# A change to a kernel

A Trainium2 kernel in raw Bass. Each change is traced through the code before it is run; then its result is given, and at the end why.

## The inputs

From the reference program:

~~~python
D_MODEL = 1024
BATCH = 1
SEQ = 256
DEPTH = 4
CHUNK = 64
N_MIXERS = 3
HEAD_DIM = 64
N_HEADS = D_MODEL // HEAD_DIM
D_FF = -(-8 * D_MODEL // (3 * 256)) * 256
RMS_EPS = 1e-6
ROPE_THETA = 10000.0
RW_DECAY_LORA = max(32, int(round(1.8 * D_MODEL ** 0.5 / 32)) * 32)
RW_AAA_LORA = max(32, int(round(1.8 * D_MODEL ** 0.5 / 32)) * 32)
RW_MV_LORA = max(32, int(round(1.3 * D_MODEL ** 0.5 / 32)) * 32)
RW_GATE_LORA = max(32, int(round(0.6 * D_MODEL ** 0.8 / 32)) * 32)
RW_GN_EPS = HEAD_DIM * 1e-5
SB_QBLOCK = 128
DS_TOPK_MAX = 256
DS_IDX_HEADS = 8
DS_IDX_DIM = 64
DS_QBLOCK = CHUNK
DS_IN_WIDTH = 3 * D_MODEL + DS_IDX_HEADS * DS_IDX_DIM + DS_IDX_DIM + DS_IDX_HEADS
N_RWKV = (DEPTH + 2) // 3
N_SB = (DEPTH + 1) // 3
N_DSA = DEPTH // 3
DEPTH_2 = 2
GRID_W = 64
CTX_LEN = 256
EPS = 1e-6
N_MOD = 9
D_FF_2 = 2816
CONV_A_W = 256
CONV_A_K = 3
SGU_W = 256
SGU_GROUPS = 4
SGU_GROUP_W = SGU_W // SGU_GROUPS
CHUNK_2 = 128
DA_HEADS = 4
DA_HEAD_DIM = 64
CONF_W = 256
def setup_inputs(seed=0):
    out = dict(first_inputs(seed))
    for name, value in second_inputs(seed + 1).items():
        if name != "x":
            out[name + "_2"] = value
    return out
def setup_inputs(seed=0):
    import zlib
    import numpy as np
    out = dict(_drawn_inputs(seed))
    spreads = {}
    factors = {'norm_mix': 3.098,
     'norm_ffn': 3.861,
     'rw_w1': 8.0,
     'rw_w2': 8.0,
     'rw_a0': 3.478,
     'rw_v0': 8.0,
     'rw_v1': 3.573,
     'rw_v2': 3.525,
     'rw_k_k': 5.325,
     'rw_k_a': 3.224,
     'rw_ln_w': 7.197,
     'rw_ln_b': 7.513,
     'ds_q_norm': 8.0,
     'ds_k_norm': 8.0,
     'norm_g_2': 4.588,
     'sgu_b_2': 56.1,
     'lam_p_2': 3.077,
     'subln_g_2': 200.0,
     'conf_db_2': 64.0,
     'conf_ln_g_2': 200.0,
     'conf_ln_b_2': 200.0,
     'final_g_2': 23.686}
    for name, (base, spread) in spreads.items():
        noise = np.random.default_rng([zlib.crc32(name.encode()), seed]).standard_normal(out[name].shape)
        drawn = base * np.exp(spread * noise) if base else spread * noise
        out[name] = jnp.asarray(drawn.astype(out[name].dtype))
    for name, factor in factors.items():
        out[name] = (out[name] * factor).astype(out[name].dtype)
    return out
~~~

## The kernel

This version passes the check below. Parts that the changes do not touch are left out, as marked.

~~~python
from contextlib import ExitStack, contextmanager
import numpy as np
import concourse.bass as bass
import concourse.mybir as mybir
F32 = mybir.dt.float32
F32R = mybir.dt.float32r
ACT = mybir.ActivationFunctionType
ALU = mybir.AluOpType
AX_X = mybir.AxisListType.X
P = 128
S = 256
TT = S // P
D = 1024
C = D // P
# ... lines 15 to 21 left out
L_W, L_A, L_G, L_V = 64, 64, 160, 32
# ... lines 23 to 26 left out
DECAY = float(np.exp(np.float64(-0.5)))
# ... lines 28 to 30 left out
RING = 4
KPAN = 8
D2 = 2
N_MOD = 9
# ... lines 35 to 53 left out
    def at(self, eng, sem):
        return self.seen.get((sem, name_of(eng)), 0)
    def start(self, eng, sem, value):
        self.seen[sem, name_of(eng)] = value
    def after(self, eng, sem, n=1):
        have = self.at(eng, sem) + n
        self.start(eng, sem, have)
        if (sem, name_of(eng)) in self.turns:
            i, per = self.turns[sem, name_of(eng)]
            assert have > 0
            return i * per + have
        return have if have > 0 else None
# ... lines 66 to 72 left out
        for sem, k in per.items():
# ... lines 74 to 93 left out
    return Projection(name, C, [(w, 0, 0, 1, 0, operand)], by_chunk=True)
def pair(name, w_a, col_a, kc_a, w_b, col_b, kc_b, n_out, operand_a, operand_b):
    return Projection(name, n_out // P, [(w_a, col_a, 0, kc_a, 0, operand_a), (w_b, col_b, 0, kc_b, 1, operand_b)])
def constants():
# ... lines 98 to 100 left out
    parts = {}
# ... lines 102 to 139 left out
    at, cols, n = {}, [], 0
    for name, a in parts.items():
        a = np.asarray(a, np.float32)
        at[name] = (n, a.shape[1])
# ... lines 144 to 147 left out
    rows, at, n = [], {}, 0
# ... lines 149 to 151 left out
        at[name] = n
# ... lines 153 to 156 left out
    rows, at, n = [], {}, 0
    for name, k in (("conv_a_w_2", CA_K * D2), ("conf_dw_2", CF_K * D2), ("conf_db_2", D2),
                    ("conf_ln_g_2", D2), ("conf_ln_b_2", D2)):
        at[name] = n
# ... lines 161 to 163 left out
def build(nc, a, out, CONST_AT):
    VEC_ROWS, VAT, NV = vector_rows()
    VEC2_ROWS, V2AT, NV2 = vector_rows_256()
    ADA_N = 512
    ADA_ROWS = D // RING
    ADA_GROUPS = N_MOD * D // ADA_N
    ADA_FIRST = ADA_GROUPS - 4 * NCH
    ADA_SETS = 3
    with ExitStack() as ctx:
        place = [-(-nc.sbuf_base // 64) * 64]
        def sb(name, cols, dt=F32, at=None):
            off = place[0] if at is None else at
            t = nc.alloc_sbuf_tensor_at(name, [P, cols], dt, offset=off)
            if at is None:
                place[0] += -(-cols * 4 // 64) * 64
            return t
        def sem(name):
            return ctx.enter_context(nc.semaphore(name))
        def v3(t, n=S):
            return t[:, :].rearrange("p (c t) -> p c t", t=n)
        SLOT = KPAN * P
        AW = S + 64
# ... lines 186 to 192 left out
        a_at = place[0]
        AH, AL = sb("AH", C * AW, F32R), sb("AL", C * S, F32R)
        VEC = sb("VEC", C * AW, at=a_at)
# ... lines 196 to 207 left out
        W = []
# ... lines 209 to 216 left out
        VF = sb("VF", C * S)
        l_at = place[0]
# ... lines 219 to 225 left out
        def const(name):
            o, n = CONST_AT[name]
            return cst[:, o:o + n]
        VEC_v, VEC2_v = v3(VEC, AW)[:, :, AW - NV:AW], v3(VEC2, NV2)
        def vec(name, row, c):
            return VEC_v[:, c, VAT[name] + row:VAT[name] + row + 1]
        def vec_b(name, row):
            return VEC_v[:, :, VAT[name] + row:VAT[name] + row + 1].to_broadcast([P, C, S])
        counts = Counts()
        after, repeat = counts.after, counts.repeat
        const_landed = sem("const_landed")
        rows_landed = sem("rows_landed")
        x_rows_landed = sem("x_rows_landed")
        rows2_landed = sem("rows2_landed")
        const_rest_landed = sem("const_rest_landed")
# ... lines 241 to 246 stand in the diff
        ada_landed = [sem(f"ada_landed{i}") for i in range((ADA_SETS - 1) * RING)]
        hi_ready = sem("hi_ready")
        lo_ready = sem("lo_ready")
        panels_done = sem("panels_done")
        bank_free = sem("bank_free")
# ... lines 252 to 266 left out
        dve_step = sem("dve_step")
        act_step = sem("act_step")
        out_landed = sem("out_landed")
        head_in = sem("head_in")
        head_sums = sem("head_sums")
        head_taken = sem("head_taken")
        root_ready = sem("root_ready")
        lora_in = sem("lora_in")
        lora_mid = sem("lora_mid")
        lora_act = sem("lora_act")
        lora_out = sem("lora_out")
        lora_taken = sem("lora_taken")
# ... lines 279 to 282 left out
        exp_ready = sem("exp_ready")
# ... lines 284 to 364 left out
        for layer in range(DEPTH):
# ... lines 366 to 414 left out
        def steps_of(eng, g, per, step, peel=False, last_straight=False):
            full = g.steps // g.body
            first = 1 if peel or any(counts.at(eng, x) < 0 for x in per) else 0
# ... lines 418 to 429 left out
        def load_panel(sp, g, s, slot, k=0):
# ... lines 431 to 434 left out
            src = w[k0 * P:(k0 + nk) * P, bass.ds(s * g.width + col, g.width)].rearrange("(c p) m -> p c m", p=P)
# ... lines 436 to 444 left out
        def sp_direct(sp, name):
# ... lines 446 to 449 left out
            for rnd in range(ADA_GROUPS):
                if rnd == 1:
                    sp.wait_ge(panels_done, before)
                for j in range(RING):
# ... lines 454 to 459 left out
                    src = w[quarter * ADA_ROWS:(quarter + 1) * ADA_ROWS, group * ADA_N:(group + 1) * ADA_N]
# ... lines 461 to 492 left out
        def act_panels(act, name, work=None, by_hand=False, then=None):
            g = G[name]
            x_next, own = NORM_AFTER.get(name, (None, False))
            split_for = SPLIT_AFTER.get(name)
            at = order.index(g)
            following = order[at + 1] if at + 1 < len(order) else None
            def step(s, j):
                for k in range(g.pps):
                    act.wait_ge(panels_done, after(act, panels_done))
                    if work:
                        work(s, j, k)
                    q = j * g.pps + k + RING
                    if isinstance(s, int) and s * g.pps + k + RING >= g.n_panels:
                        if following and not following.direct:
                            act_round(act, following, s * g.pps + k + RING - g.n_panels)
                    else:
                        act_round(act, g, q)
                    if then:
                        then(s, j, k)
                if split_for:
                    if s > 0:
                        act.wait_ge(bank_free, g.t0 + s)
                    act_high_parts(act, split_for, chunks_until(FFN[split_for].after_own, s))
                if x_next is not None and isinstance(s, int):
                    if own and s > squared[0]:
                        act.wait_ge(bank_free, g.t0 + s)
                    act_squares(act, x_next, s if own else min(C, squared[0] + 2))
            if by_hand:
                return lambda s: step(s, s % g.body)
            n = g.body * g.pps
            per = {panels_done: n, **{r: 16 * n // RING for r in raw_landed}}
            if work:
                per |= work.per
            if then:
                per |= then.per
            steps_of(act, g, per, step, peel=then is not None, last_straight=True)
# ... lines 529 to 594 left out
        def pe_panels(pe, name, fills=1, by_hand=False, chunked=False, chunk_ready=operand_ready, after_first=None):
# ... lines 596 to 603 left out
            def tokens_step(s, j):
                for k, (_, _, k0, nk, _, (oh, ol)) in enumerate(g.panels):
                    slot = (g.p0 + j * g.pps + k) % RING
                    pe.wait_ge(lo_ready, after(pe, lo_ready))
                    for tt in range(TT):
                        if k == 0:
                            free_bank()
                        ps = bank[(g.t0 + j * g.tiles + tt) % RING][:, 0:g.width]
# ... lines 612 to 618 left out
            def step(s, j):
# ... lines 620 to 622 left out
                for k, (_, _, k0, nk, tile, (oh, ol)) in enumerate(g.panels):
                    slot = (g.p0 + j * g.pps + k) % RING
                    ps = bank[(g.t0 + j * g.tiles + tile) % RING]
# ... lines 626 to 645 left out
        def dve_tiles(dve, name, take, per=None, by_hand=False):
            g = G[name]
            def step(s, j):
                dve.wait_ge(panels_done, after(dve, panels_done, g.pps))
                take(s, j, [bank[(g.t0 + j * g.tiles + t) % RING] for t in range(g.tiles)])
            if by_hand:
                return lambda s: step(s, s % g.body)
            steps_of(dve, g, {panels_done: g.body * g.pps, **{k: v * g.body for k, v in (per or {}).items()}}, step)
            dve.wait_ge(bank_free, tiles_of(name))
        def take_copy(dve, dst, scale=None):
            def take(s, j, banks):
                o = dst[:, bass.ds(s * S, S)]
                if scale is None:
                    dve.tensor_copy(o, banks[0][:, 0:S]).then_inc(bank_free, 1)
                else:
                    dve.tensor_scalar(o, banks[0][:, 0:S], scale, None, ALU.mult).then_inc(bank_free, 1)
            return take
# ... lines 663 to 676 left out
        def split(dve, src, dst=None):
            hi, lo = dst or A
            n = src.shape[1] // S
            src = src[:, :].rearrange("p (c t) -> p c t", t=S)
            dve.tensor_copy(hi[:, 0:n], src).then_inc(dve_step, 1)
            dve.wait_ge(dve_step, after(dve, dve_step))
            dve.tensor_tensor(lo[:, 0:n], src, hi[:, 0:n], ALU.subtract).then_inc(operand_ready, 1)
            dve.wait_ge(operand_ready, after(dve, operand_ready))
        def act_norm(act, x, h=None, shift=None):
# ... lines 686 to 688 left out
            act.activation(STD[:, :], bank[4][:, 0:S], ACT.Sqrt, bias=eps[:, 0:1], scale=1.0 / D).then_inc(std_ready, 1)
            if h is None:
                return
            for c in range(C):
                o, i = AH_v[:, c, 0:S], h[:, c * S:(c + 1) * S]
                act.wait_ge(h_ready, after(act, h_ready))
                if shift:
                    act.activation(o, i, ACT.Identity, bias=shift(c)).then_inc(hi_part, 1)
                else:
                    act.activation(o, i, ACT.Copy).then_inc(hi_part, 1)
# ... lines 699 to 730 left out
        def tiles_of(name):
            return G[name].t0 + G[name].n_tiles
# ... lines 733 to 738 left out
        def act_ffn(act, name):
# ... lines 740 to 742 left out
            def gate(s, j, k):
                if k == 0 and isinstance(s, int) and s == 0:
                    act.wait_ge(sums_ready, after(act, sums_ready))
                    act.activation(STD[:, :], bank[4][:, 0:S], ACT.Sqrt, bias=eps[:, 0:1], scale=1.0 / D).then_inc(std_ready, 1)
# ... lines 747 to 763 left out
        def pe_ffn_down(pe, name, by_hand=False):
            return pe_panels(pe, f"{name}.down", chunked=True, chunk_ready=hidden_ready, by_hand=by_hand)
        def dve_ffn(dve, name):
# ... lines 767 to 775 left out
            def step(s, j):
# ... lines 777 to 783 left out
                if f.shift is not None:
                    dve.tensor_reduce(offset[:, 2:3], banks[1][:, S:S + 2], AX_X, ALU.add)
# ... lines 786 to 790 left out
                else:
                    op = dve.scalar_tensor_tensor(hidden, up, offset[:, 2:3], silu[b][:, :], ALU.add, ALU.mult)
# ... lines 793 to 796 left out
                dve.wait_ge(dve_step, after(dve, dve_step))
                dve.tensor_tensor(HL[:, o], hidden, HH[:, o], ALU.subtract).then_inc(hidden_ready, 1)
                dve.wait_ge(hidden_ready, after(dve, hidden_ready))
# ... lines 800 to 807 stand in the diff
                if c % 2 or c == chunks - 1:
                    mm.then_inc(head_sums, 1)
        def dve_heads(dve, take, chunks=C, first=4):
            for c in range(0, chunks, 2):
                dve.wait_ge(head_sums, after(dve, head_sums))
                n = min(2, chunks - c) * S
                op = take(slice(c * S, c * S + n), bank[first + c // 2][:, 0:n])
            return op
        def act_inverse_root(act, t):
            act.activation(t, t, ACT.Ln).then_inc(act_step, 1)
# ... lines 818 to 824 stand in the diff
        Q4 = 512
        N_, GBQ, GCP, GCQ = (CTX[:, k * Q4:(k + 1) * Q4] for k in range(4))
        L_, VT, BT, CT = (W[7][:, k * Q4:(k + 1) * Q4] for k in range(4))
        work = [sb(f"scan{k}", Q4, at=l_at + k * Q4 * 4) for k in range(7)]
        IY, IX, IT, LOFF, RHS, SOL, STATE = (t[:, :] for t in work)
        KK_MIN = 1e-24
        HALF = [slice(h * Q4 // 2, (h + 1) * Q4 // 2) for h in range(2)]
        INV_BANKS = [(bank[0], bank[1], bank[2]), (bank[3], bank[4], bank[6])]
        OUT_BANKS, STATE_BANKS = (bank[5], bank[4]), (bank[2], bank[6])
        ADA_BANK = bank[7]
# ... lines 835 to 841 stand in the diff
        def lora_parts(layer):
            parts = [("w", RW_XB, lw1, L_W), ("a", RW_XB, la1, L_A)]
            if layer:
                parts.append(("v", RW_XA, lv1, L_V))
            return parts + [("g", RW_XB, lg1, L_G)]
        def sp_lora(sp, j):
# ... lines 848 to 853 left out
            sp.dma_start(lgv2[0:32, :], a["rw_g2"][j][P:L_G, :]).then_inc(lora_landed, 16)
            if j:
                sp.dma_start(lv1[:, :].rearrange("p (c m) -> p c m", m=L_V),
# ... lines 857 to 862 stand in the diff
                pe.wait_ge(lora_taken, after(pe, lora_taken, 4))
            base = {"w": 0, "a": 64, "v": 32, "g": 0}[name]
            m = min(n, P)
            w3 = w1[:, :].rearrange("p (c m) -> p c m", m=n)
            for c in range(C):
                mm = pe.matmul(bank[4][base:base + m, 0:S], w3[:, c, 0:m], x[:, c * S:(c + 1) * S],
                               start=c == 0, stop=c == C - 1)
            if n > P:
                for c in range(C):
# ... lines 872 to 878 stand in the diff
                o, cols = bank[4 + t % 4][:, 0:S], slice(t * P, (t + 1) * P)
                if name == "w":
                    mm = pe.matmul(o, lwa2[0:64, cols], lora_wa[0:64, :], start=True, stop=True)
                elif name == "a":
                    mm = pe.matmul(o, lwa2[64:128, cols], lora_wa[64:128, :], start=True, stop=True)
                elif name == "v":
                    mm = pe.matmul(o, lgv2[32:64, cols], lora_gv[32:64, :], start=True, stop=True)
                else:
                    pe.matmul(o, lg2[:, cols], lora_g[:, :], start=True, stop=False)
# ... lines 888 to 893 stand in the diff
                op = act.activation(lora_wa[0:64, :], bank[4][0:64, 0:S], ACT.Tanh)
            elif name == "a":
                op = act.activation(lora_wa[64:128, :], bank[4][64:128, 0:S], ACT.Copy)
            elif name == "v":
                op = act.activation(lora_gv[32:64, :], bank[4][32:64, 0:S], ACT.Copy)
            else:
# ... lines 900 to 905 stand in the diff
                o, i = dst[:, t * S:(t + 1) * S], bank[4 + t % 4][:, 0:S]
                if name == "g":
                    op = act.activation(o, i, ACT.Copy)
                else:
                    b = vec("rw_v0", 0, t) if name == "v" else vec(f"rw_{name}0", j, t)
                    op = act.activation(o, i, ACT.Sigmoid, bias=b)
                op.then_inc(lora_taken, 1)
# ... lines 913 to 918 left out
        def act_entry(act, layer):
            if layer:
# ... lines 921 to 923 left out
                act.activation(STD[:, :], bank[4][:, 0:S], ACT.Sqrt, bias=eps[:, 0:1], scale=1.0 / D).then_inc(std_ready, 1)
            tile = act_panels(act, f"rw{layer}.r", by_hand=True)
            def high(c):
                act.wait_ge(mixed_ready, after(act, mixed_ready))
                act.activation(AH_v[:, c, 0:S], rw_mixed(c), ACT.Copy).then_inc(hi_part, 1)
            for c in range(C):
# ... lines 930 to 932 left out
                act.activation(RW_H[:, c * S:(c + 1) * S], rw_h(c), ACT.Copy).then_inc(h_copied, 1)
# ... lines 934 to 940 left out
        def pe_entry(pe, layer):
# ... lines 942 to 948 left out
            for k in range(C):
# ... lines 950 to 952 left out
                for t in range(C):
                    ps = bank[t // 2][:, (t % 2) * S:(t % 2 + 1) * S]
# ... lines 955 to 959 left out
        def dve_entry(dve, layer):
# ... lines 961 to 970 left out
            for i in range(C + 2):
# ... lines 972 to 976 left out
                if 1 <= i <= C:
# ... lines 978 to 980 left out
                    dve.tensor_tensor(RW_D[:, o + 1:o + S], rw_h(c)[:, 0:S - 1], RW_H[:, o + 1:o + S],
                                      ALU.subtract).then_inc(dve_step, 1)
# ... lines 983 to 985 left out
                    dve.scalar_tensor_tensor(rw_mixed(c), RW_D[:, o:o + S], vec("rw_mix", 2 * layer, c), rw_h(c),
                                             ALU.mult, ALU.add).then_inc(mixed_ready, 1)
                if i >= 2:
                    c = i - 2
                    dve.wait_ge(hi_part, after(dve, hi_part))
                    dve.tensor_tensor(AL_v[:, c, :], rw_mixed(c), AH_v[:, c, 0:S], ALU.subtract).then_inc(operand_ready, 1)
            dve.wait_ge(mixed_ready, after(dve, mixed_ready, 2))
            dve.wait_ge(operand_ready, after(dve, operand_ready, 2))
        def dve_take_r(dve, layer):
            dve.wait_ge(panels_done, after(dve, panels_done, C))
            for b in range(RING):
                dve.tensor_copy(RW_R[:, b * 2 * S:(b + 1) * 2 * S], bank[b][:, :]).then_inc(bank_free, 2)
            dve.wait_ge(bank_free, tiles_of(f"rw{layer}.r"))
        def act_rwkv(act, layer):
            j = layer // 3
            parts = lora_parts(layer)
            act_entry(act, layer)
            if layer == 0:
                act_cond(act)
# ... lines 1005 to 1020 stand in the diff
                    act.activation(t, bank[5 + k % 2][:, :], ACT.Copy).then_inc(turned_taken, 1)
                act.wait_ge(rhs_ready, after(act, rhs_ready))
                act.activation(RHS, bank[3][:, :], ACT.Copy).then_inc(rhs_taken, 1)
                for lv in range(1, 6):
                    for h, banks in zip(HALF, INV_BANKS):
                        act.wait_ge(inv_half, after(act, inv_half))
                        act.activation(IT[:, h], banks[0][:, h], ACT.Copy).then_inc(inv_half_taken, 1)
                act_ada_rows(act, ADA_BANK, 4)
                for h, banks in zip(HALF, INV_BANKS):
                    act.wait_ge(sol_ready, after(act, sol_ready))
                    act.activation(SOL[:, h], banks[0][:, h], ACT.Copy, scale=-1.0).then_inc(sol_taken, 1)
                act_ada_place(act, layer // 3, ADA_BANK, ADA_FIRST + 4 * ch, 4)
            out_panels = G[f"rw{layer}.out"]
            for slot in range(RING):
                counts.start(act, raw_landed[slot], 16 * out_panels.p0 // RING)
                act_round(act, out_panels, slot)
            act.wait_ge(head_taken, after(act, head_taken))
            act_inverse_root(act, RW_Y[:, :])
            act_panels(act, f"rw{layer}.out")
        def pe_ada_half(pe, rnd, half, ps):
            for j in range(RING):
                group, quarter = ada_panel_of(rnd, j)
                row = group if group < ADA_FIRST else (group - ADA_FIRST) % RING
# ... lines 1044 to 1057 left out
        def act_ada_rows(act, ps, groups):
            act.wait_ge(direct_used, after(act, direct_used, RING * groups))
            act.activation(ada_tok[0:32 * groups, :], ps[0:32 * groups, :], ACT.Copy).then_inc(ada_rows, 1)
# ... lines 1061 to 1067 left out
        def pe_ada_start(pe, layer):
            for slot in range(RING):
                counts.start(pe, raw_landed[slot], 16 * G[f"ada{layer // 3}"].p0 // RING)
            pe.wait_ge(bank_free, tiles_of(f"rw{layer}.v"))
# ... lines 1072 to 1075 left out
        def pe_scan(pe, layer):
            V = rw_values(layer)
# ... lines 1078 to 1158 left out
        def pe_rwkv(pe, layer):
            parts = lora_parts(layer)
            pe_entry(pe, layer)
            if layer == 0:
                pe_small_tables(pe)
            pe.wait_ge(lora_landed, after(pe, lora_landed, 16 * (9 if layer else 7)))
# ... lines 1165 to 1179 stand in the diff
            pe_panels(pe, f"rw{layer}.out")
        def dve_scan(dve, layer):
            def masked(dst, src, mask):
                return dve.tensor_tensor(dst.rearrange("p (c t) -> p c t", t=DH), src.rearrange("p (c t) -> p c t", t=DH),
                                         const(mask).unsqueeze(1).to_broadcast([P, dst.shape[1] // DH, DH]), ALU.mult)
            def eye_minus(t):
                v = t.rearrange("p (c t) -> p c t", t=DH)
                return dve.scalar_tensor_tensor(v, v, -1.0, const("eye64").unsqueeze(1).to_broadcast([P, C, DH]),
                                                ALU.mult, ALU.add)
            wend = WEND[:, :].rearrange("p (c n) -> p c n", n=NCH)
            for ch in range(NCH):
# ... lines 1191 to 1212 left out
                for k, h in enumerate(HALF):
                    dve.wait_ge(chunk_out, after(dve, chunk_out))
                    cs = slice(k * C // 2, (k + 1) * C // 2)
# ... lines 1216 to 1219 left out
                    src = STATE_BANKS[k][:, h]
                    if ch:
                        dve.tensor_tensor(STATE[:, h], STATE[:, h], src, ALU.add).then_inc(dve_step, 1)
                        dve.wait_ge(dve_step, after(dve, dve_step))
                        src = STATE[:, h]
                    dve.tensor_tensor(STATE[:, h].rearrange("p (c t) -> p c t", t=DH), src.rearrange("p (c t) -> p c t", t=DH),
                                      wend[:, cs, ch:ch + 1].to_broadcast([P, C // 2, DH]), ALU.mult).then_inc(state_ready, 1)
                    dve.wait_ge(state_ready, after(dve, state_ready))
            y.then_inc(head_in, 1)
            dve.wait_ge(head_in, after(dve, head_in))
        def dve_rwkv(dve, layer):
            j = layer // 3
            V = rw_values(layer)
            dve_entry(dve, layer)
            def mixed(k, dst):
                for c in range(C):
                    cs = slice(c * S, (c + 1) * S)
# ... lines 1237 to 1239 left out
            mixed(3, RW_XB).then_inc(lora_in, 1)
            dve.wait_ge(lora_in, after(dve, lora_in))
            mixed(1, RW_XA).then_inc(dve_step, 1)
# ... lines 1243 to 1246 left out
            split(dve, RW_XA)
            dve.wait_ge(lora_mid, after(dve, lora_mid))
            mixed(4, RW_XB).then_inc(lora_in, 1)
            dve.wait_ge(lora_in, after(dve, lora_in))
            op = mixed(2, RW_XA)
            if layer:
                op.then_inc(lora_in, 1)
                dve.wait_ge(lora_in, after(dve, lora_in))
            else:
                op.then_inc(dve_step, 1)
                dve.wait_ge(dve_step, after(dve, dve_step))
# ... lines 1258 to 1311 stand in the diff
            dve_scan(dve, layer)
            y, yc = RW_Y, RW_P
            dve_heads(dve, lambda s, ps: dve.scalar_tensor_tensor(
                yc[:, s], ps, -1.0 / DH, y[:, s], ALU.mult, ALU.add)).then_inc(dve_step, 1)
            dve.wait_ge(dve_step, after(dve, dve_step))
            dve.tensor_tensor(b[:, :], yc[:, :], yc[:, :], ALU.mult).then_inc(head_in, 1)
            dve.wait_ge(head_in, after(dve, head_in))
            dve_heads(dve, lambda s, ps: dve.tensor_scalar(y[:, s], ps, 1.0 / DH, GN_EPS, ALU.mult, ALU.add)).then_inc(head_taken, 1)
            dve.wait_ge(head_taken, after(dve, head_taken))
# ... lines 1321 to 1323 left out
            dve.wait_ge(lora_taken, after(dve, lora_taken, 8))
            for c in range(C):
                cs = slice(c * S, (c + 1) * S)
                op = dve.scalar_tensor_tensor(yc[:, cs], yc[:, cs], vec("rw_ln_w", j, c), RW_BONUS[:, cs], ALU.mult, ALU.add)
            op.then_inc(dve_step, 1)
            dve.wait_ge(dve_step, after(dve, dve_step))
            for c in range(C):
                cs = slice(c * S, (c + 1) * S)
# ... lines 1332 to 1341 left out
        SB_N = SB_AT[TT]
# ... lines 1343 to 1347 left out
        SB_BANK = (4, 5, 2, 3)
        def head_rows(hd):
            return slice(DH * (hd % 2), DH * (hd % 2) + DH), hd // 2
        def pe_sb(pe):
# ... lines 1352 to 1354 left out
            pe.wait_ge(bank_free, tiles_of("sb.v"))
# ... lines 1356 to 1404 left out
        def act_sb(act):
# ... lines 1406 to 1409 left out
            def softplus(pair_):
# ... lines 1411 to 1413 left out
                for hd in pair_:
                    act.wait_ge(act_step, after(act, act_step))
                    act.activation(SB_SP[hd % 4], SB_SP[hd % 4], ACT.Exp, scale=-1.0).then_inc(act_step, 1)
                for hd in pair_:
                    act.wait_ge(act_step, after(act, act_step))
                    act.activation(SB_SP[hd % 4], SB_SP[hd % 4], ACT.Ln, bias=1.0).then_inc(exps_ready, 1)
            softplus(pairs[0])
            for g, pair_ in enumerate(pairs):
                if g + 1 < len(pairs):
                    softplus(pairs[g + 1])
                for hd in pair_:
                    act.wait_ge(logit_ready, after(act, logit_ready))
                    act.activation(SB_LOG[hd % 8], SB_LOG[hd % 8], ACT.Exp).then_inc(att_raw, 1)
# ... lines 1427 to 1429 left out
        def dve_sb(dve, layer):
# ... lines 1431 to 1434 left out
            def masked(hd):
                b = hd % 4
                dve.wait_ge(exps_ready, after(dve, exps_ready))
                ps = bank[SB_BANK[b]][:, 0:SB_N]
# ... lines 1439 to 1769 left out
        def sp_setup(sp):
            sp.dma_start(cst[:, 0:IDENT], a["const"][:, 0:IDENT]).then_inc(const_landed, 16)
# ... lines 1772 to 1784 left out
        def sp_const_rest(sp):
            sp.dma_start(cst[:, IDENT:], a["const"][:, IDENT:]).then_inc(const_rest_landed, 16)
        N_TABLES = len(VEC2_ROWS) + 7
        def pe_turn_in(pe, src, quarters=((0, 0), (1, 1), (2, 2), (3, 3))):
# ... lines 1789 to 1806 left out
        def pe_small_tables(pe):
# ... lines 1808 to 1810 left out
            pe.transpose(bank[5][:, 2 * NV2:2 * NV2 + 12], ROWS3[0:12, :], const("ident")[0:12, 0:12]).then_inc(vec_turned, 1)
# ... lines 1812 to 1818 left out
        def dve_setup(dve):
# ... lines 1820 to 1833 left out
            dve.tensor_copy(VEC_v, bank[6][:, 0:C * NV].rearrange("p (c n) -> p c n", n=NV)).then_inc(vec_ready, 1)
# ... lines 1835 to 1840 left out
        def act_setup(act):
# ... lines 1842 to 1848 left out
            act.activation(X_SUMS, X_SUMS, ACT.Sqrt, bias=eps[:, 0:1], scale=1.0 / D).then_inc(std_ready, 1)
        def pe_turn_out(pe, src):
            pe.wait_ge(turn_in, after(pe, turn_in))
            for k in range(4):
                tt, half = k // 2, k % 2
                for q in range(4):
                    c = half * 4 + q
                    mm = pe.transpose(bank[k][:, q * P:(q + 1) * P], src[:, c * S + tt * P:c * S + (tt + 1) * P], const("ident"))
# ... lines 1857 to 1865 left out
                sp.dma_start(out[0, tt * P:(tt + 1) * P, :], OUTROWS[:, tt * D:(tt + 1) * D]).then_inc(out_landed, 16)
            sp.wait_ge(out_landed, after(sp, out_landed, 16 * TT))
        STREAM = {"x": X, "c": CTX}
# ... lines 1869 to 1875 stand in the diff
            for n, name in enumerate(("c_2", "c_ctx_2")):
                op = act.activation(cond[:, :].rearrange("p (c n) -> p c n", n=32)[:, :, n:n + 1],
                                    VEC_v[:, :, VAT[name]:VAT[name] + 1], ACT.Silu)
            op.then_inc(cond_ready, 1)
        def act_lambda(act):
            act.wait_ge(lam_sums, after(act, lam_sums))
            act.activation(LAM[:, 0:2], bank[6][:, 0:2], ACT.Exp).then_inc(lam_exp, 1)
        def pe_lambda(pe):
            pe.wait_ge(lam_in, after(pe, lam_in))
            pe.matmul(bank[6][:, 0:2], const("headones"), LAM[:, 2:4], start=True, stop=True).then_inc(lam_sums, 1)
        def dve_lambda_in(dve, l):
            v = VEC3[:, 2 + 4 * l:6 + 4 * l].rearrange("p (a b) -> p a b", b=2)
            dve.tensor_tensor(LAM[:, 2:4], v[:, :, 0], v[:, :, 1], ALU.mult).then_inc(lam_in, 1)
            dve.wait_ge(lam_in, after(dve, lam_in))
        def dve_lambda_out(dve, l):
            dve.wait_ge(lam_exp, after(dve, lam_exp))
            dve.tensor_tensor(LAM[:, 4:5], LAM[:, 1:2], LAM[:, 0:1], ALU.subtract).then_inc(dve_step, 1)
            dve.wait_ge(dve_step, after(dve, dve_step))
            dve.tensor_scalar(LAM[:, 5:6], LAM[:, 4:5], -lam_init[l], None, ALU.add).then_inc(dve_step, 1)
            dve.wait_ge(dve_step, after(dve, dve_step))
        def dve_modulation(dve, l):
            dve.wait_ge(ada_ready, (1 + NCH) * (l + 1))
            b4 = both[l][:, :].rearrange("p (n c s) -> p n c s", c=C, s=2)
            row = VAT["b_ada_2"] + l * N_MOD
            bias = VEC_v[:, :, row:row + N_MOD].rearrange("p c n -> p n c")
            for k, s in enumerate("xc"):
                m = MOD[l, s]
                dve.tensor_tensor(m.rearrange("p (n c) -> p n c", c=C), b4[:, :, :, k], bias, ALU.add).then_inc(dve_step, 1)
                dve.wait_ge(dve_step, after(dve, dve_step))
                for n in range(3):
                    g = VAT["norm_g_2"] + 3 * l + n
                    dve.scalar_tensor_tensor(
                        GAIN[l, s][:, n * C:(n + 1) * C], m[:, (3 * n + 1) * C:(3 * n + 2) * C], 1.0,
                        VEC_v[:, :, g], ALU.add, ALU.mult).then_inc(dve_step, 1)
# ... lines 1910 to 1922 left out
        for layer in range(DEPTH):
# ... lines 1924 to 1992 left out
        def pe_total(pe, src, chunks=2):
# ... lines 1994 to 2022 left out
        def pe_diff(pe, s):
            parts = keys_of(s)
# ... lines 2025 to 2052 left out
        def act_diff(act, s):
            nk = S * len(keys_of(s))
            def powers(u):
                b = u % 2
                act.wait_ge(da_max, after(act, da_max))
                for m in range(2):
                    op = act.activation(DP[b][m][:, 0:nk], bank[4 + m][:, 0:nk], ACT.Exp, scale=DA_D ** -0.5,
                                        bias=da_top[:, 4 * b + m:4 * b + m + 1],
# ... lines 2061 to 2533 left out
    table, at = constants()
# ... lines 2535 to 2542 left out
~~~

## The check

Each version is built for the chip and then run in the instruction-level simulator with its race detector on. The run must end, and the outputs must be finite and agree with the reference within bounds. A version can fail by a data race, a semaphore race, a deadlock, NaN or inf, wrong values, a read of memory that it has not written, or a refusal by the build. The simulator fills memory that was never written with NaN and refuses most reads of bytes that still belong to an earlier tile.

## Change 1, to the kernel above

~~~diff
--- before.py
+++ after.py
@@ -241,6 +241,9 @@
         diag_ready = sem("diag_ready")
         rstd_ready = sem("rstd_ready")
         h_copied = sem("h_copied")
+        keys_ready = sem("keys_ready")
+        blend_ready = sem("blend_ready")
+        bonus_ready = sem("bonus_ready")
         mixed_ready = sem("mixed_ready")
         lora_landed = sem("lora_landed")
         raw_landed = [sem(f"raw_landed{i}") for i in range(RING)]
@@ -800,8 +803,8 @@
             counts.start(dve, bank_free, g.t0)
             steps_of(dve, g, {panels_done: 4, gate_ready: 0, silu_ready: 2, bank_free: 4, dve_step: 4, hidden_ready: 2}, step)
             dve.wait_ge(bank_free, tiles_of(f"{name}.up"))
-        def pe_heads(pe, mat, src, chunks=C, first=4):
-            pe.wait_ge(head_in, after(pe, head_in))
+        def pe_heads(pe, mat, src, chunks=C, first=4, ready=head_in):
+            pe.wait_ge(ready, after(pe, ready))
             for c in range(chunks):
                 mm = pe.matmul(bank[first + c // 2][:, (c % 2) * S:(c % 2 + 1) * S], mat, src[:, c * S:(c + 1) * S],
                                start=True, stop=True)
@@ -818,7 +821,9 @@
             act.wait_ge(act_step, after(act, act_step))
             act.activation(t, t, ACT.Exp, scale=-0.5).then_inc(root_ready, 1)
         offset = sb("offset", 4)
+        LAM = sb("LAM", 8)
         RW_H, RW_D, RW_XA, RW_XB, RW_R, RW_K, RW_A, RW_CUM, RW_G = W[0], W[1], W[2], CTX, W[3], W[4], W[6], W[7], W[8]
+        RW_T, KEPT = W[8], LAM
         RW_Q, RW_P, RW_B, RW_C, RW_Y, RW_BONUS = W[3], W[0], W[1], W[4], W[6], W[2]
         lora_wa, lora_g, lora_gv = silu[0], silu[1], hid
         WEND = sb("WEND", C * NCH)
@@ -835,7 +840,7 @@
         VISITS = 1 + 5 * 4 + 4
         ADA_VISITS = (0, 3, 6, 9, 12, 15, 18, 20)
         cond = sb("cond", C * 32)
-        ada_tok = sb("ada_tok", ADA_N, at=l_at + 7 * Q4 * 4)
+        ada_tok = sb("ada_tok", ADA_N, at=a_at + C * AW * 4)
         both = [sb(f"both{l}", N_MOD * C * 2) for l in range(D2)]
         def rw_values(layer):
             return VF if layer == 0 else W[5]
@@ -857,6 +862,9 @@
                                             a["rw_v1"][j - 1].rearrange("(c p) m -> p c m", p=P)).then_inc(lora_landed, 16)
                 sp.dma_start(lgv2[32:64, :], a["rw_v2"][j - 1]).then_inc(lora_landed, 16)
         def pe_lora(pe, part, first=False):
+            pe_lora_in(pe, part, first)
+            pe_lora_out(pe, part)
+        def pe_lora_in(pe, part, first=False):
             name, x, w1, n = part
             pe.wait_ge(lora_in, after(pe, lora_in))
             if not first:
@@ -872,7 +880,10 @@
                     mm = pe.matmul(bank[5][0:n - P, 0:S], w3[:, c, P:n], x[:, c * S:(c + 1) * S],
                                    start=c == 0, stop=c == C - 1)
             mm.then_inc(lora_mid, 1)
-            pe.wait_ge(lora_act, after(pe, lora_act))
+        def pe_lora_out(pe, part, act_known=False):
+            name = part[0]
+            if not act_known:
+                pe.wait_ge(lora_act, after(pe, lora_act))
             for t in range(C):
                 if t >= 4:
                     pe.wait_ge(lora_taken, after(pe, lora_taken))
@@ -888,6 +899,9 @@
                     mm = pe.matmul(o, lgv2[0:32, cols], lora_gv[0:32, :], start=False, stop=True)
                 mm.then_inc(lora_out, 1)
         def act_lora(act, part, j):
+            act_lora_mid(act, part)
+            act_lora_out(act, part, j)
+        def act_lora_mid(act, part):
             name = part[0]
             act.wait_ge(lora_mid, after(act, lora_mid))
             if name == "w":
@@ -900,6 +914,8 @@
                 act.activation(lora_g[:, :], bank[4][:, 0:S], ACT.Sigmoid)
                 op = act.activation(lora_gv[0:32, :], bank[5][0:32, 0:S], ACT.Sigmoid)
             op.then_inc(lora_act, 1)
+        def act_lora_out(act, part, j):
+            name = part[0]
             dst = {"w": RW_CUM, "a": RW_A, "v": RW_XA, "g": RW_G}[name]
             for t in range(C):
                 act.wait_ge(lora_out, after(act, lora_out))
@@ -1005,16 +1021,38 @@
             act_lora(act, parts[0], j)
             act_panels(act, f"rw{layer}.k")
             act_lora(act, parts[1], j)
-            act_panels(act, f"rw{layer}.v")
-            for part in parts[2:]:
-                act_lora(act, part, j)
+            if layer:
+                act_lora(act, parts[2], j)
+            act.wait_ge(bank_free, tiles_of(f"rw{layer}.k"))
+            act.wait_ge(lora_in, after(act, lora_in, len(parts)))
+            for c in range(C):
+                cs, scale = slice(c * S, (c + 1) * S), vec("rw_k_k", j, c)
+                act.activation(RW_P[:, cs], RW_K[:, cs], ACT.Copy, scale=scale)
+                op = act.activation(RW_B[:, cs], RW_K[:, cs], ACT.Square, scale=scale)
+            op.then_inc(keys_ready, 1)
+            tile = act_panels(act, f"rw{layer}.v", by_hand=True)
+            tile(0)
+            act_lora_mid(act, parts[-1])
+            tile(1)
+            act.wait_ge(lora_taken, after(act, lora_taken, 8 * len(parts)) - 8)
+            for c in range(C):
+                cs = slice(c * S, (c + 1) * S)
+                op = act.activation(RW_T[:, cs], RW_A[:, cs], ACT.Identity, scale=vec("rw_k_a", j, c), bias=KEPT[:, c:c + 1])
+            op.then_inc(blend_ready, 1)
+            tile(2)
+            tile(3)
             act.wait_ge(head_taken, after(act, head_taken))
-            act_inverse_root(act, RW_BONUS[:, :])
+            act_inverse_root(act, RW_T[:, :])
             act.wait_ge(decay_ready, after(act, decay_ready))
-            act.activation(RW_CUM[:, :], RW_XB[:, :], ACT.Exp, scale=-DECAY).then_inc(exp_ready, 1)
-            act.activation(RW_XB[:, :], RW_XB[:, :], ACT.Exp, scale=DECAY).then_inc(exp_ready, 1)
+            act.activation(RW_XB[:, :], RW_CUM[:, :], ACT.Exp, scale=DECAY).then_inc(exp_ready, 1)
+            act.wait_ge(exp_ready, after(act, exp_ready))
+            act.activation(RW_CUM[:, :], RW_CUM[:, :], ACT.Exp, scale=-DECAY).then_inc(exp_ready, 1)
+            act.wait_ge(exp_ready, after(act, exp_ready))
+            for s in range(4, C):
+                tile(s)
             act_ada_rows(act, bank[0], ADA_FIRST)
             act_ada_place(act, layer // 3, bank[0], 0, ADA_FIRST)
+            act_lora_out(act, parts[-1], j)
             for ch in range(NCH):
                 for k, t in enumerate((VT, BT, CT)):
                     act.wait_ge(turned_ready, after(act, turned_ready))
@@ -1165,15 +1203,23 @@
             pe_lora(pe, parts[0], first=True)
             pe_panels(pe, f"rw{layer}.k")
             pe_lora(pe, parts[1])
-            pe_panels(pe, f"rw{layer}.v")
-            for part in parts[2:]:
-                pe_lora(pe, part)
-            pe.wait_ge(lora_taken, after(pe, lora_taken, 4))
+            tile = pe_panels(pe, f"rw{layer}.v", by_hand=True)
+            if layer:
+                pe_lora(pe, parts[2])
+            tile(0)
+            pe_lora_in(pe, parts[-1])
+            tile(1)
             if layer == 0:
                 pe.wait_ge(const_rest_landed, after(pe, const_rest_landed, 16))
-            pe_heads(pe, const("headones"), RW_D)
-            pe_heads(pe, const("headones"), RW_D)
+            pe.wait_ge(lora_act, after(pe, lora_act))
+            pe_heads(pe, const("headones"), RW_B, ready=keys_ready)
+            for s in range(2, C):
+                tile(s)
+            pe_heads(pe, const("headones"), RW_T)
             pe_ada_start(pe, layer)
+            pe.wait_ge(bonus_ready, after(pe, bonus_ready))
+            pe_lora_out(pe, parts[-1], act_known=True)
+            pe.wait_ge(lora_taken, after(pe, lora_taken, 4))
             pe_scan(pe, layer)
             pe_heads(pe, const("headones"), RW_Y)
             pe_heads(pe, const("headones"), RW_D)
@@ -1258,54 +1304,61 @@
             dve_tiles(dve, f"rw{layer}.k", take_copy(dve, RW_K))
             split(dve, RW_XA)
             dve.wait_ge(lora_mid, after(dve, lora_mid))
+            row = VAT["rw_k_a"] + j
+            dve.tensor_scalar(KEPT[:, :].unsqueeze(2), VEC_v[:, :, row:row + 1], -1.0, 1.0, ALU.mult, ALU.add)
             mixed(5, RW_XB).then_inc(lora_in, 1)
             dve.wait_ge(lora_in, after(dve, lora_in))
-            dve_tiles(dve, f"rw{layer}.v", take_copy(dve, V))
+            kk, b, t = RW_P, RW_B, RW_T
+            tile = dve_tiles(dve, f"rw{layer}.v", take_copy(dve, V), by_hand=True)
+            tile(0)
             dve.wait_ge(lora_taken, after(dve, lora_taken, 16))
-            if layer:
-                dve.wait_ge(lora_mid, after(dve, lora_mid))
-                dve.wait_ge(lora_taken, after(dve, lora_taken, 8))
-                dve.tensor_tensor(RW_D[:, :], VF[:, :], V[:, :], ALU.subtract).then_inc(dve_step, 1)
-                dve.wait_ge(dve_step, after(dve, dve_step))
-                dve.tensor_tensor(RW_D[:, :], RW_D[:, :], RW_XA[:, :], ALU.mult).then_inc(dve_step, 1)
-                dve.wait_ge(dve_step, after(dve, dve_step))
-                dve.tensor_tensor(V[:, :], V[:, :], RW_D[:, :], ALU.add)
-            kk, b = RW_P, RW_B
-            dve.tensor_tensor(v3(kk), v3(RW_K), vec_b("rw_k_k", j), ALU.mult).then_inc(dve_step, 1)
-            dve.wait_ge(dve_step, after(dve, dve_step))
-            dve.tensor_tensor(b[:, :], kk[:, :], kk[:, :], ALU.mult).then_inc(head_in, 1)
-            dve.wait_ge(head_in, after(dve, head_in))
-            t = RW_BONUS
-            dve.scalar_tensor_tensor(v3(t), v3(RW_A), -1.0, vec_b("rw_k_a", j), ALU.add, ALU.mult).then_inc(dve_step, 1)
-            dve.wait_ge(dve_step, after(dve, dve_step))
-            dve.scalar_tensor_tensor(RW_K[:, :], t[:, :], 1.0, RW_K[:, :], ALU.add, ALU.mult).then_inc(dve_step, 1)
-            dve.wait_ge(dve_step, after(dve, dve_step))
-            dve_heads(dve, lambda s, ps: dve.tensor_scalar(t[:, s], ps, KK_MIN, None, ALU.max)).then_inc(head_taken, 1)
-            dve.wait_ge(head_taken, after(dve, head_taken))
-            dve.wait_ge(lora_mid, after(dve, lora_mid))
             if layer == 0:
                 dve.wait_ge(const_rest_landed, after(dve, const_rest_landed, 16))
             for c in range(C):
                 cs = slice(c * S, (c + 1) * S)
-                op = dve.tensor_tensor_scan(RW_XB[:, cs], const("carry"), RW_CUM[:, cs], 0.0, ALU.mult, ALU.add)
+                op = dve.tensor_tensor_scan(RW_CUM[:, cs], const("carry"), RW_CUM[:, cs], 0.0, ALU.mult, ALU.add)
             op.then_inc(decay_ready, 1)
             dve.wait_ge(decay_ready, after(dve, decay_ready))
-            dve.tensor_tensor(b[:, :], RW_R[:, :], RW_K[:, :], ALU.mult).then_inc(dve_step, 1)
-            dve.wait_ge(dve_step, after(dve, dve_step))
-            dve.tensor_tensor(v3(b), v3(b), vec_b("rw_r_k", j), ALU.mult).then_inc(head_in, 1)
-            dve.wait_ge(head_in, after(dve, head_in))
+            tile(1)
+            dve.wait_ge(blend_ready, after(dve, blend_ready))
+            dve.tensor_tensor(RW_K[:, :], t[:, :], RW_K[:, :], ALU.mult).then_inc(dve_step, 1)
+            dve.wait_ge(dve_step, after(dve, dve_step))
+            dve_heads(dve, lambda s, ps: dve.tensor_scalar(t[:, s], ps, KK_MIN, None, ALU.max)).then_inc(head_taken, 1)
+            dve.wait_ge(head_taken, after(dve, head_taken))
+            tile(2)
+            tile(3)
             dve.wait_ge(root_ready, after(dve, root_ready))
             dve.tensor_tensor(kk[:, :], kk[:, :], t[:, :], ALU.mult).then_inc(dve_step, 1)
             dve.wait_ge(dve_step, after(dve, dve_step))
-            dve_heads(dve, lambda s, ps: dve.tensor_tensor(t[:, s], ps, V[:, s], ALU.mult))
+            tile(4)
+            for c in range(C):
+                cs = slice(c * S, (c + 1) * S)
+                op = dve.scalar_tensor_tensor(t[:, cs], RW_R[:, cs], vec("rw_r_k", j, c), RW_K[:, cs], ALU.mult, ALU.mult)
+            op.then_inc(head_in, 1)
+            dve.wait_ge(head_in, after(dve, head_in))
+            tile(5)
             dve.tensor_tensor(b[:, :], kk[:, :], RW_A[:, :], ALU.mult).then_inc(dve_step, 1)
             dve.wait_ge(dve_step, after(dve, dve_step))
+            tile(6)
+            tile(7)
+            dve.wait_ge(bank_free, tiles_of(f"rw{layer}.v"))
+            if layer:
+                dve.wait_ge(head_sums, counts.at(dve, head_sums) + C // 2)
+                dve.wait_ge(lora_taken, after(dve, lora_taken, 8))
+                dve.tensor_tensor(t[:, :], VF[:, :], V[:, :], ALU.subtract).then_inc(dve_step, 1)
+                dve.wait_ge(dve_step, after(dve, dve_step))
+                dve.tensor_tensor(t[:, :], t[:, :], RW_XA[:, :], ALU.mult).then_inc(dve_step, 1)
+                dve.wait_ge(dve_step, after(dve, dve_step))
+                dve.tensor_tensor(V[:, :], V[:, :], t[:, :], ALU.add).then_inc(dve_step, 1)
+                dve.wait_ge(dve_step, after(dve, dve_step))
+            dve_heads(dve, lambda s, ps: dve.tensor_tensor(RW_BONUS[:, s], ps, V[:, s], ALU.mult)).then_inc(bonus_ready, 1)
+            dve.wait_ge(lora_mid, after(dve, lora_mid, len(lora_parts(layer)) - 2))
+            dve.wait_ge(exp_ready, after(dve, exp_ready))
             dve.wait_ge(exp_ready, after(dve, exp_ready))
             g64 = [x[:, :].rearrange("p (g t) -> p g t", t=CHUNK) for x in (kk, RW_CUM)]
             dve.tensor_tensor(g64[0][:, :, 1:CHUNK], g64[0][:, :, 1:CHUNK], g64[1][:, :, 0:CHUNK - 1], ALU.mult)
             dve.tensor_copy(WEND[:, :].unsqueeze(2), g64[1][:, :, CHUNK - 1:CHUNK])
             dve.tensor_tensor(RW_Q[:, :], RW_R[:, :], RW_CUM[:, :], ALU.mult)
-            dve.wait_ge(exp_ready, after(dve, exp_ready))
             dve.tensor_tensor(RW_C[:, :], RW_K[:, :], RW_XB[:, :], ALU.mult)
             dve.tensor_tensor(b[:, :], b[:, :], RW_XB[:, :], ALU.mult).then_inc(scan_in, 1)
             dve.wait_ge(scan_in, after(dve, scan_in))
@@ -1869,7 +1922,6 @@
         mods, gains = sb("mods", 4 * N_MOD * C), sb("gains", 4 * 3 * C)
         MOD = {(l, s): mods[:, (2 * l + k) * N_MOD * C:(2 * l + k + 1) * N_MOD * C] for l in range(D2) for k, s in enumerate("xc")}
         GAIN = {(l, s): gains[:, (2 * l + k) * 3 * C:(2 * l + k + 1) * 3 * C] for l in range(D2) for k, s in enumerate("xc")}
-        LAM = sb("LAM", 8)
         lam_init = [0.8 - 0.6 * float(np.exp(-0.3 * l)) for l in range(D2)]
         def act_cond(act):
             act.wait_ge(vec_ready, after(act, vec_ready))
~~~

### Trace

1. Hunks in order.
 - Adds semaphores keys_ready, blend_ready and bonus_ready.
 - `pe_heads` takes `ready`.
 - LAM is allocated earlier. RW_T = W[8] (the bytes of RW_G) and KEPT = LAM are added.
 - ada_tok moves from l_at+7·2048 to a_at + C·AW·4.
 - `pe_lora` and `act_lora` are each split into an inner part (banks 4, 5) and an outer part (banks 4 to 7).
 - ACT takes over the key scale, its square and the blend. v is run by hand in tiles. Both exps read RW_CUM. The g output moves after the ada placement.
 - PE interleaves v tiles, the g input part and both head sums; the g output comes after bonus_ready.
 - DVE interleaves v tiles, scans RW_CUM in place, and uses RW_T in place of RW_BONUS as scratch.
 - The old LAM line is removed.

2. Operands. KEPT is [P,8], so `KEPT[:, :].unsqueeze(2)` is [P,8,1] and matches `VEC_v[:, :, row:row + 1]`. The blend gives k_a·A + (1−k_a), equal to the old 1 + (A−1)·k_a. Square with scale gives (k_k·K)². ScalarE takes scale and bias as immediates or per-partition pointers, by the Trainium skill's ScalarE activation tables page. That page mentions special operand handling for Copy without detail, so Copy with a pointer scale keeps a small doubt. The scan's in-place output uses the same addresses as its input, element for element.

3. Is KEPT visible to ACT? DVE writes it without an increment, then `mixed(5, RW_XB).then_inc(lora_in, 1)`. ACT waits `after(act, lora_in, len(parts))`. Layer 0 increments are mixed 3, 4, 5 = 3 = len(parts). Layer 3 adds mixed 2 = 4, cumulative 7. The increment is on a later DVE instruction of a strict FIFO. The same wait protects ACT's overwrite of RW_P (= RW_H) and RW_B (= RW_D), whose last readers are `mixed`.

4. lora_taken, PE. The first part waits 4 in its output; each later part waits 4 at its input and 4 at its output; 4 more close the layer. Layer 0: 4+4+4+4(g in)+4(g out)+4 = 24 = 8·3. ACT's added wait is 24−8 = 16 in layer 0 and 24+32−8 = 48 in layer 3: w, a (and v) stored, so RW_A is complete. DVE: 16+8 in layer 0, 16+8+8 in layer 3, ending at 56. The sums agree.

5. lora_mid on DVE: 1 + 1 + (len−2) = 3, and 4 with v. lora_act on PE: one per part; g's is waited explicitly and `act_known=True` skips the second. exp_ready: two increments, two ACT waits, two DVE waits. All close.

6. PSUM banks 4 to 7. The g input writes 4 and 5 after `lora_taken` of the previous part. ACT reads them and increments lora_act. PE waits lora_act before `pe_heads(..., RW_B, ready=keys_ready)`. The second heads pass waits head_in, which DVE raises only after its first `dve_heads`. The g output waits bonus_ready, raised by the last op of the second `dve_heads`. The scan waits the last four lora_taken. Every reuse of these banks is ordered.

7. RW_T and RW_G share W[8]. Chain: ACT blend → blend_ready → DVE K·t → dve_step → max into t → head_taken → ACT Ln/Exp → root_ready → DVE kk·t → dve_step → t = R·r_k·K → head_in → PE. In layer 3 DVE overwrites t with VF−V; has PE finished reading it? `dve.wait_ge(head_sums, counts.at(dve, head_sums) + C // 2)` waits all 4 increments. ACT's RW_G write follows lora_out, which follows bonus_ready.

8. RW_XB and RW_CUM. ACT writes RW_XB after its own lora_mid wait for g, so the PE read has ended. The first exp reads RW_CUM, ACT waits exp_ready, then the second overwrites RW_CUM in place. DVE waits both before WEND and RW_Q. RW_K: ACT's reads precede blend_ready, and DVE's in-place product follows it.

9. RW_XA in layer 3: the v output now precedes the v panels. Is DVE's `split(dve, RW_XA)` finished? PE makes `tile = pe_panels(..., by_hand=True)` before `pe_lora(pe, parts[2])`; the operand wait stands in left-out lines 596 to 603. The placement supports an operand_ready wait there, but the line itself is unseen.

10. Deadlock, v tiles over four banks and four panels ahead. PE tile 4 needs DVE tile 0 and ACT tile 0; tile 5 both tile 1; tile 6 both tile 2; tile 7 both tile 3. ACT tiles 2 and 3 precede its head_taken wait. DVE tiles 2 and 3 follow the first heads, which need PE only through tile 1, plus keys_ready, lora_act and blend_ready; ACT gives those after tile 1. DVE's root_ready precedes DVE tile 4; ACT reaches root after tile 3 and head_taken. DVE tiles 5 to 7 need PE tiles 5 to 7, whose banks came from DVE tiles 1 to 3. The second PE heads pass comes after tile 7, and DVE reads it after tile 7. No cycle.

11. const_rest_landed is now needed after v tile 0 (DVE) and tile 1 (PE). SP's order is left out. The old PE wait preceded `pe_ada_start`, so the DMA had to be issued before the direct rounds that need ada consumption. Raw loads of v panels 0 to 7 need only conversions of panels 0 to 3, done ahead of tile 0. No cycle appears from the printed lines.

12. ACT's g output stands after `act_ada_place`, while PE's stands after `pe_ada_start`. If PE's first placement sat inside pe_scan there would be a cycle, since PE waits lora_taken first. Lines 1072 to 1075 are left out, so nothing printed shows that case.

13. ada_tok: AH is 8·320·4 = 10240 bytes, a multiple of 64, so the new offset is AL's start; 2048 bytes fit in AL's 8192. ACT's first write waits direct_used; those matmuls follow PE's v tiles, the readers of AL. The next AL write comes after DVE's head sums, which PE issues after pe_scan. The old place bordered the l_at region that carries scan tiles; g's weights now live longer, which fits the move. The scan's l_at writes by ACT follow lora_out; DVE's first ones are left out.

14. LAM: KEPT is used in rwkv layers 0 and 3; lambda belongs to the second network. Its call order is left out, and ada tables for that network are made in rwkv layers 0 and 3, so its lambda use would follow.

15. No fault follows from the printed lines. The riskiest new access is RW_T's reuse in layer 3, closed by the head_sums wait of C // 2. Remaining doubt lies in the pointer-scaled Copy and the unseen ada and operand lines. The forecast is a pass.

Verdict before the run: it passes the check (chance of passing: 80 in 100).

### Result

The version passed the check.

## Why change 1 passed

A near version deadlocked:

~~~text
DeadlockException: Deadlock detected!
simulate(): machine quiescent with 20 timeline(s) still parked — deadlock:
  core 0 I-11386: parked on SemWait { wait: SyncWait { sync_type: semaphore, id: 162, ant_name: Some("scan_in"), wait_mode: sem_ge_imm, wait_value: Some(1), wait_reg: None }, receive_overhead_ns: 12 }
  core 0 I-329: parked on SemWait { wait: SyncWait { sync_type: semaphore, id: 159, ant_name: Some("direct_used"), wait_mode: sem_ge_imm, wait_value: Some(9), wait_reg: None }, receive_overhead_ns: 0 }
[cut]
~~~

From that version to this one:

~~~diff
--- before.py
+++ after.py
@@ -1360,5 +1360,4 @@
             dve.tensor_copy(WEND[:, :].unsqueeze(2), g64[1][:, :, CHUNK - 1:CHUNK])
             dve.tensor_tensor(RW_Q[:, :], RW_R[:, :], RW_CUM[:, :], ALU.mult)
-            dve.wait_ge(exp_ready, after(dve, exp_ready))
             dve.tensor_tensor(RW_C[:, :], RW_K[:, :], RW_XB[:, :], ALU.mult)
             dve.tensor_tensor(b[:, :], b[:, :], RW_XB[:, :], ALU.mult).then_inc(scan_in, 1)
~~~

`exp_ready` is where this change could most easily have broken. ACT raises it exactly twice per RWKV layer, and its order has changed: the first increment now marks `RW_XB` and the second marks `RW_CUM`, which ACT overwrites in place. DVE's `WEND` copy and its `g64` product read `RW_CUM`, so both increments must be met before them. Two `dve.wait_ge(exp_ready, after(dve, exp_ready))` lines now stand there.

The code's rule is that `after` adds its `n`, one by default, to the engine's count at each call, so the waits must not ask for more than the increments give. The old second wait, before the `RW_C` product, would now be a third, so it had to go, and it is gone.

The near version kept it. In layer 0, DVE would then ask for 1, 2 and 3 while ACT gives 2. DVE stops before `.then_inc(scan_in, 1)`. The message shows a wait parked on `scan_in` at 1. It also shows one on `direct_used` at 9. `ADA_FIRST` is 18 − 16 = 2, so `act_ada_rows` asks for RING·2 = 8 before the scan; the ninth use likely belongs to the scan that PE never entered. The message does not print the `exp_ready` wait, but the two versions differ in that line alone.

The pass was in the simulator; a chip run is not run.

The trace in hindsight. Step 5 decided it: "two increments, two ACT waits, two DVE waits" is the balance that the near version broke. Step 8 adds that both precede `WEND` and `RW_Q`.

Step 10 is false in "ACT gives those after tile 1". `keys_ready` is raised before `tile(0)` and `lora_act` before `tile(1)`; only `blend_ready` follows `tile(1)`. The absence of a cycle stands.

Step 9 (operand wait), step 11 (SP order), step 12 (`pe_ada_start`), step 13 (the `l_at` neighbours) and step 14 (lambda order) rested on left-out lines. The pass settles these, and step 2's doubt over a scaled Copy, for the simulator only.

To carry over. When a change reorders or regroups waits on a counted semaphore, recount one layer's increments against every wait on each engine, and check that the wait left at its old place was removed.
